# A change to a kernel

A Trainium2 kernel in raw Bass. Each change is traced through the code before it is run; then its result is given, and at the end why.

## The inputs

From the reference program:

~~~python
D_MODEL = 1024
BATCH = 1
SEQ = 512
DEPTH = 2
GRID_W = 64
CTX_LEN = 256
MLA_HEADS = 8
QK_NOPE = 64
QK_ROPE = 32
V_HEAD = 64
Q_LORA = 384
KV_LORA = 256
AXIS_ROPE = QK_ROPE // 2
ROPE_BASE = 10000.0
Q_BLOCK = 128
FNET_GROUPS = 4
FNET_GROUP_W = 64
FNET_W = FNET_GROUPS * FNET_GROUP_W
HYENA_W = 256
HYENA_CONV = 3
FILTER_EMB = 33
FILTER_ORDER = 64
DECAY_TARGET = 1e-2
FAST_DECAY_PCT = 0.3
SLOW_DECAY_PCT = 1.5
MLA_W = MLA_HEADS * V_HEAD
MIX_W = MLA_W + FNET_W + HYENA_W
OFF_Q = 0
OFF_KV = OFF_Q + Q_LORA
OFF_KR = OFF_KV + KV_LORA
OFF_F = OFF_KR + QK_ROPE
OFF_H = OFF_F + FNET_W
IN_W = OFF_H + 3 * HYENA_W
D_FF = 4 * D_MODEL
N_MOD = 6
EPS = 1e-6
N_MIXERS = 2
N_A_LAYERS = (DEPTH + 1) // 2
N_B_LAYERS = DEPTH // 2
HG_EXPAND = 128
HG_HEADS = D_MODEL // HG_EXPAND
HG_KDIM = HG_EXPAND
HG_VDIM = D_MODEL // HG_HEADS
HG_CHUNK = 32
ATT_HEAD_DIM = 128
ATT_HEADS = D_MODEL // ATT_HEAD_DIM
DILATED_GROUPS = ((128, 1), (512, 4), (2048, 16))
ROPE_THETA = 500000.0
def setup_inputs(seed=0):
    out = dict(first_inputs(seed))
    for name, value in second_inputs(seed + 1).items():
        if name != "x":
            out[name + "_2"] = value
    return out
def setup_inputs(seed=0):
    import zlib
    import numpy as np
    out = dict(_drawn_inputs(seed))
    spreads = {}
    factors = {'ctx': 3.389,
     'norm1_g': 2.864,
     'q_norm_g': 8.0,
     'kv_norm_g': 7.142,
     'hy_conv_b': 8.0,
     'hy_b1': 8.0,
     'hy_freq': 8.0,
     'hy_b2': 8.0}
    for name, (base, spread) in spreads.items():
        noise = np.random.default_rng([zlib.crc32(name.encode()), seed]).standard_normal(out[name].shape)
        drawn = base * np.exp(spread * noise) if base else spread * noise
        out[name] = jnp.asarray(drawn.astype(out[name].dtype))
    for name, factor in factors.items():
        out[name] = (out[name] * factor).astype(out[name].dtype)
    return out
~~~

## The kernel

This version passes the check below. Parts that the changes do not touch are left out, as marked.

~~~python
import itertools
import math
from contextlib import ExitStack, contextmanager
import numpy as np
import concourse.bass as bass
from concourse import mybir
F32 = mybir.dt.float32
F32R = mybir.dt.float32r
I32 = mybir.dt.int32
ALU = mybir.AluOpType
ACT = mybir.ActivationFunctionType
AX = mybir.AxisListType.X
P = 128
D = 1024
KD = D // P
LX, LC = 512, 256
T = LX + LC
X_COLS, C_COLS = (0, LX), (LX, T)
DEPTH = 2
EPS = 1e-6
HEADS, NOPE, ROPE, VDIM = 8, 64, 32, 64
QK = NOPE + ROPE
# ... lines 23 to 48 left out
    def __init__(self, nc, name, step=1):
        self.sem = nc.alloc_semaphore(name)
        self.step, self.start, self.sent = step, 0, 0
        self.turn = None
# ... lines 53 to 56 left out
    def at(self, n):
        value = (self.start + n) * self.step
        return value if self.turn is None else value + self.turn[0] * (self.turn[1] * self.step)
# ... lines 60 to 65 left out
class Signals:
# ... lines 67 to 92 left out
        self.landed = signal("landed", "tables_landed", 16)
# ... lines 94 to 116 left out
    def landing(self, name):
        return self.called(name, 16)
# ... lines 119 to 131 left out
    def stage(self, nc, own=False):
        before = list(self.named)
# ... lines 134 to 141 left out
    def loop(self, nc, n, **per_turn):
        before = {s: s.start for s in self.all()}
# ... lines 144 to 157 left out
    def __init__(self, ctx, nc, name, shape):
        self.hi = ctx.enter_context(nc.sbuf_tensor(name + "_hi", shape, F32R))
        self.lo = ctx.enter_context(nc.sbuf_tensor(name + "_lo", shape, F32R))
        self.parts = (self.hi, self.lo)
class SplitAt:
    def __init__(self, nc, name, shape, at):
        size = 4 * shape[1] * shape[2]
        self.hi = nc.alloc_sbuf_tensor_at(name + "_hi", shape, F32R, offset=at)
        self.lo = nc.alloc_sbuf_tensor_at(name + "_lo", shape, F32R, offset=at + size)
        self.parts = (self.hi, self.lo)
class Side:
    def __init__(self, w, s, c0, n, bias):
        self.w, self.s, self.c0, self.n, self.bias = w, s, c0, n, bias
class Unit:
    def __init__(self, src, kt, n, jobs):
        self.src, self.kt, self.n, self.jobs = src, kt, n, jobs
    def place(self, slot):
        return slot[:, 0:self.kt * self.n].rearrange("p (k n) -> p k n", k=self.kt)
    def pieces(self, slot):
        if not isinstance(self.src, tuple):
            return [(self.place(slot), self.src)]
        to = self.place(slot).rearrange("p k (s n) -> p s k n", s=2)
        return [(to[:, s], src) for s, src in enumerate(self.src)]
class Job:
    def __init__(self, w, a, acts, kt, m, n, engine, evac, kind="keep", hidden=None, dst=None, needs=(),
                 after=(), weights_first=True, square=None, where=None, make=None, taken=None, unit=None,
                 ready=None):
        self.where = where
        self.unit, self.ready = unit, ready or {}
        self.make, self.taken = make, taken
        self.w, self.a, self.acts, self.kt, self.m, self.n = w, a, acts, kt, m, n
        self.engine, self.evac, self.kind, self.hidden, self.dst = engine, evac, kind, hidden, dst
        self.needs, self.after, self.weights_first = needs, after, weights_first
        self.square, self.wide, self.sums, self.by_pool, self.slow = square, None, None, False, False
def cut(w, r0, r1, c0, n=UNIT, jobs=()):
    src = w[r0:r1, bass.ds(c0, n)].rearrange("(k p) n -> p k n", p=P)
# ... lines 194 to 197 left out
    for at in itertools.chain((BEFORE,), main):
# ... lines 199 to 213 left out
    def gpsimd(self, pool):
        yield from ()
class Region:
    def __init__(self, S, M, slots, banks):
        self.S, self.M, self.slots, self.banks = S, M, slots, banks
        self.jobs, self.units, self.sides, self.taken = [], [], [], {}
        self.landed, self.loaded = [0] * RING, M.loaded
        M.loaded = 0
        self.held, self.slot_turn = {}, -1
        self.group_of = {}
        self.count = {"act": 0, "dve": 0}
        self.halved, self.n_wide, self.n_sums, self.last_sums = {}, 0, 0, None
        self.n_split = self.n_square = self.turn = self.norms = self.norm_batches = self.posts = self.blocks_split = 0
# ... lines 227 to 263 left out
        self.banks, self.turn = banks, 0
# ... lines 265 to 274 left out
    def wait_done(self, eng, j):
        done = self.S.by_act if j.engine == "act" else self.S.by_dve
        eng.wait_ge(done.sem, done.at(j.nth))
    def sync(self, sp):
        S, M = self.S, self.M
# ... lines 280 to 287 left out
    def products(self, pe, j, k0, k1, base, share, cols=None, ready=None):
        S, M = self.S, self.M
# ... lines 290 to 339 left out
        S = self.S
# ... lines 341 to 352 left out
        S = self.S
# ... lines 354 to 368 left out
        S, M = self.S, self.M
# ... lines 370 to 381 left out
        S, M, unit = self.S, self.M, self.units[u]
        landed = S.weights[u % RING]
# ... lines 384 to 388 left out
        S, M = self.S, self.M
# ... lines 390 to 438 left out
        S, M, unit = self.S, self.M, self.units[u]
# ... lines 440 to 443 left out
        S, M = self.S, self.M
# ... lines 445 to 481 left out
    def emit(self, nc, ahead=()):
        self.M.loaded = len(ahead)
        with self.S.stage(nc) as block:
            @block.sync
            def _(sp):
                weave(self.sync(sp), [s.sync(sp) for s in self.sides])
                for u, unit in enumerate(ahead):
                    sp.wait_ge(self.S.w_lo.sem, self.S.w_lo.at(len(self.units)))
                    for to, src in unit.pieces(self.M.ring[:, u, :]):
                        sp.dma_start(to, src).then_inc(*self.S.weights[u].one)
# ... lines 492 to 503 left out
class NormThread(Thread):
    SUM_BANK = 7
    def __init__(self, R, src, a, b, width, scale, bias, split, start, squares, limit, gains=0, lag=1):
        self.S, self.M, self.src, self.a, self.b, self.width = R.S, R.M, src, a, b, width
        self.scale, self.bias, self.split, self.start, self.squares = scale, bias, split, start, squares
        self.limit, self.gains, self.lag = limit, gains, lag
        self.kk = 1024 // (b - a)
        self.n_batches = KD // self.kk
        self.first, self.batch0 = R.norms, R.norm_batches
        R.norms += 1
        R.norm_batches += self.n_batches if split else 0
        R.sides.append(self)
    def needs(self):
        return {i * self.kk: [(self.S["norm_lo"], self.batch0 + i + 1)] for i in range(self.n_batches)}
    def at(self, step):
        return self.start + min(self.lag + step, self.limit)
# ... lines 520 to 526 left out
        S, M, n = self.S, self.M, self.first
# ... lines 528 to 535 left out
        M, a, b = self.M, self.a, self.b
# ... lines 537 to 542 left out
        S = self.S
# ... lines 544 to 547 left out
    def high_parts(self, act, step, pace=0.5):
        S, a, b = self.S, self.a, self.b
        for i in range(self.n_batches):
# ... lines 551 to 561 left out
            act.activation(self.split.hi[:, ks, a:b], scr, ACT.Copy).then_inc(*S["norm_hi"].one)
    def product(self, dve, i):
        S, a, b = self.S, self.a, self.b
# ... lines 565 to 569 left out
        S = self.S
# ... lines 571 to 574 left out
        S, a, b = self.S, self.a, self.b
# ... lines 576 to 595 left out
    def __init__(self, R, sides, residual_at, *args):
        self.sides, self.wides, self.residual_at = sides, R.n_wide, residual_at
        super().__init__(R, *args)
# ... lines 599 to 601 left out
        S, M, n, a, b = self.S, self.M, self.first, self.a, self.b
# ... lines 603 to 616 left out
        S, M, a, b = self.S, self.M, self.a, self.b
# ... lines 618 to 634 left out
        S, M, a, b = self.S, self.M, self.a, self.b
# ... lines 636 to 652 left out
    def __init__(self, R, y, last, *args):
        self.y, self.last, self.sums = y, last, R.n_sums
        self.post = R.posts
        R.posts += 1
        super().__init__(R, *args)
# ... lines 658 to 660 left out
        S, M, n, a, b = self.S, self.M, self.post, self.a, self.b
# ... lines 662 to 675 left out
        S, M, n = self.S, self.M, self.post
# ... lines 677 to 689 left out
        S, M, n, a, b = self.S, self.M, self.post, self.a, self.b
# ... lines 691 to 702 left out
        S, M, n, a, b = self.S, self.M, self.post, self.a, self.b
# ... lines 704 to 711 left out
        S = self.S
# ... lines 713 to 715 left out
        S, n = self.S, self.post
# ... lines 717 to 735 left out
class LeaveThread(Thread):
    def __init__(self, R, B, dst, border, half, start):
        self.R, self.S, self.M, self.tok, self.dst, self.border, self.start = R, R.S, R.M, B.tokens, dst, border, start
        self.half = half
        self.items = [(2 * half + t, kh) for t in range(2) for kh in range(2)]
        self.banks = (0, 1, 2, 3) if half else (6,) * 4
        self.former = [R.taken[b] for b in self.banks] if half else []
        self.n0 = 4 * half
        R.sides.append(self)
    def engine(self, i):
        return "act" if i % 2 else "dve"
    def kept(self, eng, n):
# ... lines 748 to 751 left out
        S, M = self.S, self.M
        for i, ((t, kh), bank) in enumerate(zip(self.items, self.banks)):
# ... lines 754 to 764 left out
        S, M = self.S, self.M
# ... lines 766 to 768 left out
    def scalar(self, act):
        for i in (1, 3):
            yield self.start + i // 2
            to, src = self.keep(act, i)
            act.activation(to, src, ACT.Copy).then_inc(*self.S["left_by_act"].one)
    def vector(self, dve):
        for i in (0, 2):
            yield self.start + i // 2
            to, src = self.keep(dve, i)
            dve.tensor_copy(to, src).then_inc(*self.S["left_by_dve"].one)
    def sync(self, sp):
        S = self.S
# ... lines 781 to 787 left out
class SplitThread(Thread):
    def __init__(self, R, blocks, split, lo, hi, start, made=()):
        self.made = made
        self.S, self.blocks, self.split, self.lo, self.hi, self.start = R.S, blocks, split, lo, hi, start
        self.first = R.blocks_split
        R.blocks_split += len(blocks)
        R.sides.append(self)
    def needs(self):
        return {k: [(self.S["block_lo"], self.first + n + 1)] for n, (k, _) in enumerate(self.blocks)}
    def scalar(self, act):
# ... lines 798 to 800 left out
        for k, block in self.blocks:
            act.activation(self.split.hi[:, k, self.lo:self.hi], block, ACT.Copy).then_inc(*self.S["block_hi"].one)
    def vector(self, dve):
        S = self.S
# ... lines 805 to 809 left out
class SideThread(Thread):
    TURN_BANKS = (6, 5)
    WIDE = 512
    def __init__(self, R, plan, sw, sa, start, pitch, gains, lag=2, free=()):
        self.S, self.M, self.plan, self.sw, self.sa = R.S, R.M, plan, sw, sa
        self.gains, self.lag, self.free = gains, lag, free
        self.times, self.done = [start], [0]
        for side, _ in plan:
            self.times.append(self.times[-1] + pitch[side.n - 1])
            self.done.append(self.done[-1] + (KD - 1) * side.n)
        self.quiet = []
        R.sides += [self, SideStore(self)]
    def at(self, u, k):
        at = self.times[u] + (self.times[u + 1] - self.times[u]) * k / KD
        for a, b in self.quiet:
            at += b - a if at > a else 0
        return at
# ... lines 827 to 830 left out
    def sync(self, sp):
        S, n = self.S, 4 * len(self.plan)
        for i in range(n):
# ... lines 834 to 841 left out
            elif i >= 2:
                sp.wait_ge(S.side_step.sem, S.side_step.at(self.done[former] + (2 * r + 2) * self.plan[former][0].n))
# ... lines 844 to 847 left out
        S, M = self.S, self.M
# ... lines 849 to 860 left out
    def vector(self, dve):
        S, M = self.S, self.M
        for u, (side, _) in enumerate(self.plan):
            for k in range(KD):
# ... lines 865 to 871 left out
                for c in range(side.n):
# ... lines 873 to 877 left out
                    else:
                        dve.wait_ge(S.side_step.sem, S.side_step.at(self.done[u] + (k - 1) * side.n + c + 1))
# ... lines 880 to 884 left out
    def __init__(self, side):
        self.side = side
    def vector(self, dve):
        S, M, sides = self.side.S, self.side.M, self.side
# ... lines 889 to 906 left out
def feature_jobs(acts, kt, blocks, groups, engine, evac, m=P, k0=0, **more):
# ... lines 908 to 915 left out
def norm(nc, S, M, src, kt, width, groups, out, scale, bias=None, split=None, k0=0, add=None, summed=None):
# ... lines 917 to 919 left out
    with S.stage(nc) as block:
        @block.scalar
        def _(act):
# ... lines 923 to 934 left out
            for k in range(kt if add is None else 0):
# ... lines 936 to 943 left out
                if split:
                    act.wait_ge(S.scaled.sem, S.scaled.at(k + 1))
                    act.activation(split.hi[:, k0 + k, lo:hi], M.f[:, k % 2, 0:w], ACT.Copy).then_inc(*S.hi.one)
# ... lines 947 to 999 left out
def px_cut(io, l, c0, jobs=()):
# ... lines 1001 to 1034 left out
def run_braided(nc, S, threads):
    with S.stage(nc, own=True) as block:
# ... lines 1037 to 1043 left out
        def _(act):
            braid([t.scalar(act) for t in threads])
        @block.vector
        def _(dve):
            braid([t.vector(dve) for t in threads])
        @block.gpsimd
        def _(pool):
            braid([t.gpsimd(pool) for t in threads])
class BankOwners:
    def __init__(self, M):
        self.M, self.owner = M, {}
    def claim(self, pe, bank, *freed):
        for sig, n in self.owner.pop(bank, ()):
            pe.wait_ge(sig.sem, sig.at(n))
        self.owner[bank] = freed
class MixerBuffers:
    def __init__(self, nc, S, M, io, l, base):
        self.nc, self.S, self.M, self.io, self.l = nc, S, M, io, l
        self.banks = BankOwners(M)
        self.last = l == DEPTH - 1
# ... lines 1064 to 1073 stand in the diff
        self.swap = sb("mx_swap", [P, P], 93)
        self.conv = sb("mx_conv", [P, 2, LX], 93.5)
        self.turned = sb("mx_roped", [P, LX], 97.5)
        self.chan = sb("mx_chan", [P, 2 * P], 88)
        self.probs = [M.sq[:, :, :].rearrange("p a n -> p (a n)").rearrange("p (k q) -> p k q", k=6),
                      sb("mx_probs", [P, 6, 2 * P], 80)]
        self.m = sb("mx_m", [P, 2, HY], 86)
        self.flat = M.ps[:, :, :].rearrange("p a b -> p (a b)")
    def tables(self, side, nt):
        def sb(name, shape, kb):
# ... lines 1084 to 1089 stand in the diff
        self.t_in, self.t_ch, self.t_tok, self.before = t_in, t_ch, t_tok, before
        self.tok = sb("mx_tok", [P, self.nt, 2, length], 64)
        self.ab = sb("mx_ab", [P, self.nt, 2, 2, P], 80)
        self.ch0 = before.ch0 + before.nt if before else 0
        self.f0 = before.f0 + 2 if before else 0
        self.landed = 1 + (before is not None)
    def sync(self, sp):
        X, S = self.X, self.X.S
        yield self.t_in
        if not self.before:
            sp.dma_start(X.chan[:, :], X.io["fnet_channels"]).then_inc(*S.landing("channels_landed").one)
        else:
            sp.wait_ge(S["fourier_acc"].sem, S["fourier_acc"].at(self.f0))
        sp.dma_start(self.tok[:, :, :, :], X.io[f"fnet_tokens_{self.length}"])\
            .then_inc(*S.landing("token_tables_landed").one)
    def tensor(self, pe):
        X, S, M, nt, lo = self.X, self.X.S, self.X.M, self.nt, self.lo
        yield self.t_ch
        if not self.before:
            pe.wait_ge(S.landing("channels_landed").sem, S.landing("channels_landed").at(1))
# ... lines 1110 to 1116 left out
        for f in range(2):
# ... lines 1118 to 1128 left out
            mm.then_inc(*S["fourier_acc"].one)
    def vector(self, dve):
        S, M = self.X.S, self.X.M
        yield self.t_ch + 0.5
        if self.before:
            dve.wait_ge(S["fourier_acc"].sem, S["fourier_acc"].at(self.f0))
# ... lines 1135 to 1138 left out
    def scalar(self, act):
        S, M = self.X.S, self.X.M
        for f in range(2):
            yield self.t_tok[f] + 1
            act.wait_ge(S["fourier_acc"].sem, S["fourier_acc"].at(self.f0 + f + 1))
            act.activation(M.p[:, 6 + f, self.lo:self.lo + self.length], M.ps[:, self.banks[f], 0:self.length],
                           ACT.Copy).then_inc(*S["fourier_out"].one)
class LatentThread(Thread):
    def __init__(self, X, t_kv, t_q):
        self.X, self.t_kv, self.t_q = X, t_kv, t_q
        groups = [X_COLS] if X.last else [X_COLS, C_COLS]
        M = X.M
        self.parts = [(3, 2, KV_LORA, [X_COLS, C_COLS], lambda i: M.f[:, i, :], (4, 5), M.rs[:, :], "kv_norm_g"),
                      (0, 3, Q_LORA, groups, lambda i: X.q_squares[:, i, :], (6, 7), M.sq[:, 0, :], "q_norm_g")]
    def scalar(self, act):
        X, S, M = self.X, self.X.S, self.X.M
        yield 0.1
        for k0, n, _, groups, squares, _, _, _ in self.parts:
            w = groups[-1][1]
            for i in range(n):
                act.activation(squares(i)[:, 0:w], M.p[:, k0 + i, 0:w], ACT.Square).then_inc(*S["latent_sq"].one)
        yield self.t_kv + 0.5
        act.preload_act_table_set("natural_log")
        for part, (_, _, width, groups, _, banks, rs, _) in enumerate(self.parts):
# ... lines 1163 to 1170 left out
    def tensor(self, pe):
        X, S, M = self.X, self.X.S, self.X.M
        done = 0
        for part, (_, n, _, groups, squares, banks, _, _) in enumerate(self.parts):
# ... lines 1175 to 1177 left out
            for i in range(n):
                done += 1
                pe.wait_ge(S["latent_sq"].sem, S["latent_sq"].at(done))
# ... lines 1181 to 1184 left out
    def vector(self, dve):
        X, S, M = self.X, self.X.S, self.X.M
        for part, (k0, n, _, groups, _, _, rs, gain) in enumerate(self.parts):
# ... lines 1188 to 1190 left out
            for i in range(n):
                c = M.p[:, k0 + i, 0:w]
                dve.scalar_tensor_tensor(c, c, M.col(gain, X.l, i), rs[:, 0:w], ALU.mult, ALU.mult)\
                    .then_inc(*S["latent"].one)
class ValueThread(Thread):
    BANKS = (2, 3, 4, 5)
    def __init__(self, X, t_in, start):
        self.X, self.t_in, self.start = X, t_in, start
# ... lines 1199 to 1217 stand in the diff
        X, S, M = self.X, self.X.S, self.X.M
        for t in range(T // P):
            yield self.start + 1.8 * (t + 1)
            act.wait_ge(S["values_acc"].sem, S["values_acc"].at(t + 1))
            act.activation(X.v[:, t, :], M.ps[:, self.BANKS[t % 4], :], ACT.Copy).then_inc(*S["values_kept"].one)
class KeyRopeThread(Thread):
    BANK = 6
    def __init__(self, X, t_in, start):
        self.X, self.t_in, self.start = X, t_in, start
    def sync(self, sp):
        X, S = self.X, self.X.S
        yield self.t_in
        landed = S.landing("rope_landed")
        tables = X.io["rope_tables"]
        sp.dma_start(X.swap[:, :], X.io["rope_swap"]).then_inc(*landed.one)
        sp.dma_start(X.rope[NOPE:QK, :, :], tables[NOPE:QK]).then_inc(*landed.one)
        sp.dma_start(X.rope[QK:P, 1, :], tables[NOPE:QK, 1]).then_inc(*landed.one)
    def tensor(self, pe):
        X, S, M = self.X, self.X.S, self.X.M
        yield self.start
        landed = S.landing("rope_landed")
        pe.wait_ge(landed.sem, landed.at(3))
        X.banks.claim(pe, self.BANK, (S["key_rope_part"], 1))
        pe.matmul(M.ps[0:QK, self.BANK, :], X.swap[0:QK, 0:QK], M.p[0:QK, 5, 0:LX], start=True, stop=True)\
            .then_inc(*S["key_swapped"].one)
    def vector(self, dve):
        X, S, M = self.X, self.X.S, self.X.M
        yield self.start + 0.5
        r = slice(NOPE, QK)
        landed = S.landing("rope_landed")
        dve.wait_ge(landed.sem, landed.at(3))
        dve.wait_ge(S["key_swapped"].sem, S["key_swapped"].at(1))
        dve.tensor_tensor(X.turned[r, :], M.ps[r, self.BANK, :], X.rope[r, 1, :], ALU.mult)\
            .then_inc(*S["key_rope_part"].one)
# ... lines 1252 to 1313 stand in the diff
        X, S, M, h = self.X, self.X.S, self.X.M, self.head
        bank, q = self.banks[0], X.q[h % 2]
        scale = 1.0 / math.sqrt(QK)
# ... lines 1317 to 1323 stand in the diff
            dve.wait_ge(S["key_roped"].sem, S["key_roped"].at(4))
        part = S["head_rope_part"]
        dve.scalar_tensor_tensor(X.turned[r, :], M.ps[s, bank, :], scale, X.rope[s, 1, :], ALU.mult, ALU.mult)\
# ... lines 1327 to 1330 left out
        dve.tensor_tensor(q[r, 0:LX], q[r, 0:LX], X.turned[r, :], ALU.add).then_inc(*S["head_roped"].one)
class QueryWeights(Thread):
    def __init__(self, X, t_in):
        self.X, self.t_in = X, t_in
    def sync(self, sp):
        X, S = self.X, self.X.S
        yield self.t_in
        for k in range(3):
            src = X.io["w_uq"][X.l][k * P:(k + 1) * P, :].rearrange("p (h n) -> p h n", n=QK)
            sp.dma_start(X.wq[:, k, :, 0:QK], src).then_inc(*S.landing("w_uq_landed").one)
    def gpsimd(self, pool):
        X, S = self.X, self.X.S
        yield self.t_in + 1
        landed = S.landing("w_uq_landed")
# ... lines 1345 to 1347 left out
        for half in range(2):
            to, src = slice(8 * half, 8 * half + 8), slice(8 - 8 * half, 16 - 8 * half)
            o = pool.tensor_copy(halves(QK)[:, :, :, to], halves(NOPE)[:, :, :, src])
        o.then_inc(*S["w_uq_swapped"].one)
class AttendThread(Thread):
    S_BANK, T_BANK, Y_BANK = 0, 3, 5
    def __init__(self, X, start, width):
        self.X, self.start, self.width = X, start, width
        self.units = []
        for h in range(HEADS):
            self.units += [(h, i * 2 * P, 0, T) for i in range(2)] + ([] if X.last else [(h, LX, LX, LC)])
    def at(self, u, inside):
        return self.start + u * self.width + inside
# ... lines 1361 to 1363 left out
    def tensor(self, pe):
        X, S, M, units = self.X, self.X.S, self.X.M, self.units
        t_ps = X.flat[:, self.T_BANK * 512:self.T_BANK * 512 + T]
        def scores(u):
            h, q0, k0, w = units[u]
            if u == 0:
                for bank in (0, 1, 2):
                    X.banks.claim(pe, bank)
                pe.wait_ge(S["key_roped"].sem, S["key_roped"].at(4))
# ... lines 1373 to 1377 left out
            for i in range(2):
                a = 0
                while a < w:
# ... lines 1381 to 1387 stand in the diff
            w = units[u][3]
            n = 2 * u + i
            pe.wait_ge(S.probs.sem, S.probs.at(n + 1))
            if n:
                pe.wait_ge(S.probs_t.sem, S.probs_t.at(n))
            else:
                for bank in (3, 4):
                    X.banks.claim(pe, bank)
# ... lines 1396 to 1398 left out
        def values(u):
            h, _, k0, w = units[u]
# ... lines 1401 to 1403 left out
            else:
                X.banks.claim(pe, self.Y_BANK)
                pe.wait_ge(S["values_kept"].sem, S["values_kept"].at(T // P))
            for j in range(w // P):
                mm = pe.matmul(M.ps[0:VDIM, self.Y_BANK, 0:2 * P], X.v[:, k0 // P + j, h * VDIM:(h + 1) * VDIM],
# ... lines 1409 to 1420 left out
    def scalar(self, act):
        X, S, M, units = self.X, self.X.S, self.X.M, self.units
        t_ps = X.flat[:, self.T_BANK * 512:self.T_BANK * 512 + T]
        def keep(u, i):
# ... lines 1425 to 1428 left out
            if i == 0 and u == 1:
                act.wait_ge(S["fourier_acc"].sem, S["fourier_acc"].at(2 if X.last else 4))
            act.activation(X.probs[u % 2][:, 0:w // P, i * P:(i + 1) * P],
                           t_ps[:, 0:w].rearrange("p (k q) -> p k q", q=P), ACT.Copy).then_inc(*S.probs_t.one)
# ... lines 1433 to 1452 left out
    def vector(self, dve):
        X, S, M, units = self.X, self.X.S, self.X.M, self.units
# ... lines 1455 to 1468 left out
        def store(u):
# ... lines 1470 to 1472 left out
            if h >= 4 and u % X.per_head == 0 and h % 2 == 0:
                dve.wait_ge(S["hyena_out"].sem, S["hyena_out"].at(2 if X.last else 4))
# ... lines 1475 to 1488 left out
class HyenaThread(Thread):
    def __init__(self, X, sb, lo, length, t_in, t_conv, t_z, t_f, t_b, before=None):
        self.X, self.lo, self.length, self.nt, self.before = X, lo, length, length // P, before
# ... lines 1492 to 1506 left out
    def sync(self, sp):
        X, S = self.X, self.X.S
# ... lines 1509 to 1511 left out
        landed = S.landing("hyena_tables_landed")
# ... lines 1513 to 1515 left out
        sp.wait_ge(S["fourier_acc"].sem, S["fourier_acc"].at(2 if X.last else 4))
        if self.before:
            sp.wait_ge(S["hyena_mixed"].sem, S["hyena_mixed"].at(self.f0))
        sp.dma_start(self.kf[:, :, :, :], X.filters[X.l, self.length]).then_inc(*S.landing("hyena_kf_landed").one)
    def tensor(self, pe):
        X, S, M, nt, length = self.X, self.X.S, self.X.M, self.nt, self.length
# ... lines 1522 to 1529 left out
        for f in range(nt):
            yield self.t_f[f]
            bank = 6 + f % 2
            if f == 0:
                landed = S.landing("hyena_tables_landed")
                pe.wait_ge(landed.sem, landed.at(4 if self.before else 2))
# ... lines 1536 to 1555 left out
        S, M = self.X.S, self.X.M
# ... lines 1557 to 1565 left out
        X, S, M, n = self.X, self.X.S, self.X.M, self.length
# ... lines 1567 to 1573 left out
    def vector(self, dve):
        X, S, M = self.X, self.X.S, self.X.M
# ... lines 1576 to 1583 left out
        dve.wait_ge(S["fourier_acc"].sem, S["fourier_acc"].at(2 if X.last else 4))
# ... lines 1585 to 1592 left out
        for f in range(self.nt):
            yield self.t_f[f] + 3.5
            if f == 0:
                landed = S.landing("hyena_kf_landed")
                dve.wait_ge(landed.sem, landed.at(2 if self.before else 1))
                dve.wait_ge(S["fourier_acc"].sem, S["fourier_acc"].at(2 if X.last else 4))
# ... lines 1599 to 1604 left out
            k0, k1 = self.kf[:, f, 0, :], self.kf[:, f, 1, :]
# ... lines 1606 to 1627 left out
class AheadThread(Thread):
    def __init__(self, X, units, start, after=None):
        self.X, self.units, self.start, self.after = X, units, start, after
    def sync(self, sp):
        X = self.X
# ... lines 1633 to 1635 left out
        for u, unit in enumerate(self.units):
            for to, src in unit.pieces(X.M.ring[:, u, :]):
                sp.dma_start(to, src).then_inc(*X.S.weights[u].one)
        X.M.loaded = len(self.units)
def mixers(nc, S, M, io, l):
    with ExitStack() as ctx:
        base = (nc.sbuf_base + 31) // 32 * 32
        ctx.enter_context(nc.sbuf_tensor(f"mixer_slab{l}", [P, int(MIX_KB * 256)], F32))
        X = MixerBuffers(nc, S, M, io, l, base)
        X.base, X.heads, X.filters = base, [], M.filters
        both = not X.last
        T0, W = (54.0, 11.0) if both else (46.0, 10.5)
        fill = lambda u, inside=0: T0 + u * W + 6.7 + inside
        tables = X.tables("x", LX // P)
        fx = FourierThread(X, tables, 0, LX, (0, 1, 2, 3), 0, 0, (10.5, 17.4))
# ... lines 1651 to 1657 stand in the diff
                             [fill(7), fill(8)])
            some = X.tables("c", LC // P)
            fc = FourierThread(X, some, LX, LC, (6, 7), 17.5, 48.5, (50.5, 52), fx)
            hc = HyenaThread(X, some, LX, LC, (fill(9), fill(9, 1)), 28, fill(10), [fill(11), fill(11, 1.7)],
                             [fill(13), fill(13, 1.7)], hx)
            threads += [hx, fc, hc]
        else:
            threads.append(HyenaThread(X, tables, 0, LX, (3, 18), 13, fill(0),
                                       [fill(1), fill(1, 3.4), fill(3), fill(3, 3.4)], [fill(5), fill(7)]))
        threads.append(AheadThread(X, square_cuts(io["w_out"][l])[:2], 60))
        run_braided(nc, S, threads)
# ... lines 1669 to 1682 left out
        M.y = self.at("second_y", [P, KD, LX], 112)
        scr = self.at("second_scr", [P, 2, 1024], 128)
        M.scr = [scr[:, i, :] for i in range(2)]
        M.resets = self.at("resets", [P, LX], 136)
        M.causal = self.at("causal", [P, P], 138)
# ... lines 1688 to 1696 left out
    def at(self, name, shape, n, dtype=F32):
        return self.nc.alloc_sbuf_tensor_at(name, shape, dtype, offset=self.kb(n))
SIDES_IN, SIDES_LATE = range(4, 10), range(10, 12)
SIDE_PITCH = 5.4, 5.2
def first_layer(nc, S, M, io, l, B=None):
    last = l == DEPTH - 1
# ... lines 1703 to 1751 left out
    with ExitStack() as ctx:
# ... lines 1753 to 1766 left out
        else:
            sw = ctx.enter_context(nc.sbuf_tensor("side_w0", [P, 2, 2, wide], F32))
            more = ctx.enter_context(nc.sbuf_tensor("side_a0", [P, 2, wide], F32))
# ... lines 1770 to 1857 left out
class RotaryTableThread(Thread):
    def __init__(self, R, B, io, start, free):
        self.S, self.M, self.B, self.io, self.start, self.free = R.S, R.M, B, io, start, free
        R.sides.append(self)
    def sync(self, sp):
# ... lines 1863 to 1866 left out
        sp.dma_start(B.positions[:, :], io["positions_2"].to_broadcast([ROT, LX])).then_inc(*S.landing("positions_landed").one)
        sp.dma_start(B.rot_params[:, :], io["rot_params"]).then_inc(*S.landing("positions_landed").one)
        sp.dma_start(M.resets[:, :], io["chunk_resets"]).then_inc(*S.landing("chunk_tables_landed").one)
        sp.dma_start(M.causal[:, :], io["chunk_causal"]).then_inc(*S.landing("chunk_tables_landed").one)
# ... lines 1871 to 1901 left out
class RecurrenceThread(Thread):
    N_CHUNKS = LX // CHUNK
    def __init__(self, R, B, n, jobs, mix, tail):
        self.R, self.S, self.M, self.B, self.n, self.jobs, self.mix, self.tail = R, R.S, R.M, B, n, jobs, mix, tail
        self.former = [R.taken[b] for b in range(3, BANKS) if n == 0 and b in R.taken]
        self.norms = R.norms
        R.sides.append(self)
# ... lines 1909 to 1965 left out
    def high_part(self, act, n):
        S, B = self.S, self.B
        act.wait_ge(S["rec_y"].sem, S["rec_y"].at(n + 1))
        act.activation(self.mix.hi[:, n, :], B.rn, ACT.Copy).then_inc(*S["rec_hi"].one)
    def sigmoid(self, act, i, to):
# ... lines 1971 to 1974 left out
        act.activation(to, self.M.ps[:, j.bank, :], ACT.Sigmoid).then_inc(*S["rec_sig"].one)
    def scalar(self, act):
# ... lines 1977 to 1996 left out
        act.activation(B.ket, M.ps[:, 3, :], ACT.Copy).then_inc(*S["rec_ket"].one)
# ... lines 1998 to 2072 left out
    def __init__(self, nc, M, at):
        names = ("sg", "kk", "b", "eb", "nb", "ke", "qs", "gs")
        made = [nc.alloc_sbuf_tensor_at("r_" + n, [P, LX], F32, offset=at + 2048 * i) for i, n in enumerate(names)]
        self.sg, self.kk, self.b, self.eb, self.nb, self.ke, self.qs, self.gs = (m[:, :] for m in made)
        self.st = nc.alloc_sbuf_tensor_at("r_st", [P, LX // CHUNK, P], F32, offset=at + 2048 * len(names))
        f, sq = (t[:, :, :].rearrange("p a b -> p (a b)") for t in (M.f, M.sq))
        self.sqs, self.rn, self.vf = (f[:, i * LX:(i + 1) * LX] for i in range(3))
        self.at, self.ket, self.v = (sq[:, i * LX:(i + 1) * LX] for i in range(3))
# ... lines 2081 to 2110 left out
class DilatedThread(Thread):
    STEPS, ITEMS = 6, 4
    def __init__(self, R, B, n, ends, k_jobs, following):
        self.R, self.S, self.M, self.B, self.n, self.ends, self.k_jobs = R, R.S, R.M, B, n, ends, k_jobs
        self.following = following
        self.s_ps = R.M.ps[:, 3:5, :].rearrange("p a b -> p (a b)")[:, 0:T]
        self.t_ps = R.M.ps[:, 5:7, :].rearrange("p a b -> p (a b)")[:, 0:T]
        self.y_ps = R.M.ps[:, 7, :]
        self.former = [R.taken[b] for b in range(3, BANKS) if n == 0 and b in R.taken]
        R.sides.append(self)
    def at(self, u, inside=0):
        ends = self.following if self.following else [self.ends[-1]] * self.STEPS
        return ends[u] + (0 if self.following else inside)
# ... lines 2124 to 2172 left out
    def scalar(self, act):
        S, M, base = self.S, self.M, self.n * self.ITEMS
        for u in range(self.ITEMS + 1):
            yield self.at(u)
            if u >= 1:
                i = u - 1
                act.wait_ge(S.turned.sem, S.turned.at(base + i + 1))
                act.activation(M.sq[:, i % 2, :], self.t_ps, ACT.Copy).then_inc(*S.probs_t.one)
# ... lines 2181 to 2213 left out
    def __init__(self, attended):
        self.attended = attended
# ... lines 2216 to 2220 left out
    def __init__(self, attended):
        self.attended = attended
# ... lines 2223 to 2239 left out
    def __init__(self, R, dst, src, start):
        self.R, self.dst, self.src, self.start, self.batches = R, dst, src, start, R.norm_batches
        R.sides.append(self)
# ... lines 2243 to 2248 left out
    def __init__(self, nc, at, v_at, mask_at):
        def sb(name, shape, offset):
            return nc.alloc_sbuf_tensor_at("d_" + name, shape, F32, offset=offset)
        size = 2 * GROUPS2 * LX * 4
        self.qk = [sb(f"qk{b}", [P, 2 * GROUPS2, LX], at + b * size) for b in range(2)]
        self.vf = sb("vf", [P, 2, LX], at + 2 * size)
        self.swp = sb("swp", [ROT, 2, LX], at + 2 * size + 4096)
        self.v = [sb(f"v{b}", [P, GROUPS2, 4, P], v_at + b * 6144) for b in range(2)]
        self.masks = sb("masks", [P, 4 * LX + 2 * P], mask_at)
def dilated(R, io, h, B, normed):
# ... lines 2259 to 2308 left out
    last = []
# ... lines 2310 to 2322 left out
def second_network(nc, S, M, io, R, B, entered):
# ... lines 2324 to 2368 left out
    def ffn(l, normed):
# ... lines 2370 to 2424 left out
        threads = []
# ... lines 2426 to 2454 left out
class Memory:
    def __init__(self, nc, ctx):
        def sb(name, shape, dt=F32):
            return ctx.enter_context(nc.sbuf_tensor(name, shape, dt))
# ... lines 2459 to 2507 left out
    def gpsimd(self, pool):
        S, M = self.X.S, self.X.M
        yield -3
        pool.memset(self.rows[:, :, :], 0.0).then_inc(*S["rows_cleared"].one)
        pool.memset(M.ones[:, :], 1.0)
        pool.memset(M.eps[:, :], EPS)
        pool.memset(M.eps_squared[:, :], EPS * EPS)
        pool.memset(M.nmax[:, :], 0.0).then_inc(*S["constants"].one)
# ... lines 2516 to 2558 left out
    def __init__(self, X, rows, start, pitch, n):
        self.X, self.rows, self.start, self.pitch, self.n = X, rows, start, pitch, n
    def at(self, u):
        return self.start + u * self.pitch
# ... lines 2563 to 2622 left out
    def __init__(self, X, start):
        self.X, self.start = X, start
# ... lines 2625 to 2643 left out
    def __init__(self, X, lb, start):
        self.X, self.lb, self.start = X, lb, start
# ... lines 2646 to 2665 left out
    def __init__(self, X, start, pitch):
        self.X, self.start, self.pitch = X, start, pitch
        M = X.M
        self.tok = [t[:, :, :].rearrange("p a n -> p (a n)")[:, 0:D] for t in (M.f, M.sq)]
# ... lines 2670 to 2714 left out
    def __init__(self, nc, ctx, S, io, length):
        nt = length // P
        self.length, self.nt, self.io, self.S = length, nt, io, S
        sb = lambda name, shape: ctx.enter_context(nc.sbuf_tensor(f"{name}{length}", shape, F32))
        self.emb, self.decay = sb("emb", [EMB, length]), sb("decay", [P, nt, 2 * HY])
        self.tk = sb("tk", [P, nt, 2, length // 2])
        self.emb_landed, self.landed = S.landing(f"filter_emb_{length}"), S.landing(f"filter_tables_{length}")
# ... lines 2722 to 2858 left out
    def __init__(self, S, M, io):
        self.S, self.M, self.io, self.banks = S, M, io, BankOwners(M)
class StoredThread(Thread):
    def __init__(self, X, at, n):
        self.X, self.at, self.n = X, at, n
# ... lines 2864 to 2981 left out
~~~

## The check

Each version is built for the chip and then run in the instruction-level simulator with its race detector on. The run must end, and the outputs must be finite and agree with the reference within bounds. A version can fail by a data race, a semaphore race, a deadlock, NaN or inf, wrong values, a read of memory that it has not written, or a refusal by the build. The simulator fills memory that was never written with NaN and refuses most reads of bytes that still belong to an earlier tile.

## Change 1, to the kernel above

~~~diff
--- before.py
+++ after.py
@@ -1064,10 +1064,11 @@
         self.per_head = 2 if self.last else 3
         def sb(name, shape, kb):
             return nc.alloc_sbuf_tensor_at(f"{name}{l}", shape, F32, offset=base + int(1024 * kb))
-        self.wkv = sb("mx_wkv", [P, 2, HEADS, P], 0)
+        self.wkv = sb("mx_wkv", [P, 2, 2, HEADS * NOPE], 0)
         self.wq = sb("mx_wq", [P, 3, HEADS, P], 8)
         self.q = [sb(f"mx_q{b}_", [P, T], 20 + 6 * b) for b in range(2)]
         self.k = [sb(f"mx_k{b}_", [P, T], 23 + 6 * b) for b in range(2)]
+        self.k.append(nc.alloc_sbuf_tensor_at(f"mx_k2_{l}", [P, T], F32, offset=M.slab + THIRD_KEY))
         self.v = sb("mx_v", [P, T // P, HEADS * VDIM], 32)
         self.q_squares = sb("mx_qsq", [P, 3, T], 32)
         self.rope = sb("mx_rope", [P, 2, LX], 89)
@@ -1084,6 +1085,7 @@
             return self.nc.alloc_sbuf_tensor_at(f"{name}{self.l}{side}", shape, F32, offset=self.base + int(1024 * kb))
         return sb
 MIX_KB = 99.5
+THIRD_KEY = 44 * 1024
 class FourierThread(Thread):
     def __init__(self, X, sb, lo, length, banks, t_in, t_ch, t_tok, before=None):
         self.X, self.lo, self.length, self.nt, self.banks = X, lo, length, length // P, banks
@@ -1199,19 +1201,22 @@
     def sync(self, sp):
         X, S = self.X, self.X.S
         yield self.t_in
-        src = X.io["w_ukv"][X.l].rearrange("(k p) (h n) -> p k h n", p=P, n=P)
-        sp.dma_start(X.wkv[:, :, :, :], src).then_inc(*S.landing("w_ukv_landed").one)
+        for k in range(2):
+            src = X.io["w_ukv"][X.l][k * P:(k + 1) * P, :].rearrange("p (h s n) -> p h s n", s=2, n=NOPE)
+            for s in range(2):
+                to = X.wkv[:, k, s, :].rearrange("p (h n) -> p h n", n=NOPE)
+                sp.dma_start(to, src[:, :, s, :]).then_inc(*S.landing("w_ukv_landed").one)
     def tensor(self, pe):
         X, S, M = self.X, self.X.S, self.X.M
         yield self.start
         landed = S.landing("w_ukv_landed")
-        pe.wait_ge(landed.sem, landed.at(1))
+        pe.wait_ge(landed.sem, landed.at(4))
         pe.wait_ge(S["latent"].sem, S["latent"].at(2))
         for t in range(T // P):
             bank = self.BANKS[t % 4]
             X.banks.claim(pe, bank, (S["values_kept"], t + 1))
             for k in range(2):
-                mm = pe.matmul(M.ps[:, bank, :], M.p[:, 3 + k, t * P:(t + 1) * P], X.wkv[:, k, :, NOPE:P],
+                mm = pe.matmul(M.ps[:, bank, :], M.p[:, 3 + k, t * P:(t + 1) * P], X.wkv[:, k, 1, :],
                                start=k == 0, stop=k == 1)
             mm.then_inc(*S["values_acc"].one)
     def scalar(self, act):
@@ -1252,62 +1257,88 @@
         key = M.p[r, 5, 0:LX]
         dve.tensor_tensor(key, key, X.rope[r, 0, :], ALU.mult).then_inc(*S["key_rope_part"].one)
         dve.wait_ge(S["key_rope_part"].sem, S["key_rope_part"].at(2))
-        for k in X.k:
+        for k in X.k[:2]:
             dve.tensor_tensor(k[r, 0:LX], key, X.turned[r, :], ALU.add).then_inc(*S["key_roped"].one)
             dve.tensor_copy(k[r, LX:T], M.p[r, 5, LX:T]).then_inc(*S["key_roped"].one)
+class ThirdKeyThread(Thread):
+    def __init__(self, X, start):
+        self.X, self.start = X, start
+    def gpsimd(self, pool):
+        X, S = self.X, self.X.S
+        r = slice(NOPE, QK)
+        yield self.start
+        pool.wait_ge(S["w_uq_swapped"].sem, S["w_uq_swapped"].at(1))
+        pool.wait_ge(S["key_roped"].sem, S["key_roped"].at(2))
+        pool.wait_ge(S["fourier_acc"].sem, S["fourier_acc"].at(2))
+        pool.tensor_copy(X.k[2][r, :], X.k[0][r, :]).then_inc(*S["third_key_roped"].one)
 class HeadThread(Thread):
     def __init__(self, X, head, start, banks):
         self.X, self.head, self.start, self.banks = X, head, start, banks
-        self.n_act = 3 if X.last else 4
+        self.keys = head % 2 == 0
+        kept, accs = ((5, 1) if X.last else (6, 2)), ((3, 1) if X.last else (3, 2))
+        before = lambda n: head // 2 * sum(n) + head % 2 * n[0]
+        self.kept, self.n_kept = before(kept), kept[head % 2]
+        self.accs = before(accs)
         X.heads.append(self)
     def needs(self):
         S, h = self.X.S, self.head
-        return [(S["head_kept"], self.n_act * (h + 1)), (S["head_roped"], h + 1)]
+        more = [(S["third_key_roped"], 1)] if h == 2 else []
+        return [(S["head_kept"], self.kept + self.n_kept), (S["head_roped"], h + 1)] + more
     def freed(self, eng):
         X = self.X
         if self.head >= 2:
             eng.wait_ge(X.S.scores.sem, X.S.scores.at(X.per_head * (self.head - 1)))
+    def key_part(self, pe, bank, a, b):
+        X, M, h = self.X, self.X.M, self.head
+        for k in range(2):
+            mm = pe.matmul(M.ps[:, bank, 0:b - a], X.wkv[:, k, 0, h * NOPE:(h + 2) * NOPE], M.p[:, 3 + k, a:b], start=k == 0,
+                           stop=k == 1)
+        return mm
     def tensor(self, pe):
         X, S, M, h = self.X, self.X.S, self.X.M, self.head
         a, b, c = self.banks
-        done = self.n_act * h
         yield self.start
         if h == 0:
             pe.wait_ge(S["latent"].sem, S["latent"].at(5))
             pe.wait_ge(S["w_uq_swapped"].sem, S["w_uq_swapped"].at(1))
-        X.banks.claim(pe, a, (S["head_kept"], done + 1), (S["head_rope_part"], 2 * h + 2))
+        X.banks.claim(pe, a, (S["head_kept"], self.kept + 1), (S["head_rope_part"], 2 * h + 2))
         for k in range(3):
             mm = pe.matmul(M.ps[:, a, :], X.wq[:, k, h, :], M.p[:, k, 0:LX], start=k == 0, stop=k == 2)
         mm.then_inc(*S["head_acc"].one)
-        X.banks.claim(pe, b, (S["head_kept"], done + 2))
-        for k in range(2):
-            mm = pe.matmul(M.ps[0:NOPE, b, :], X.wkv[:, k, h, 0:NOPE], M.p[:, 3 + k, 0:LX], start=k == 0, stop=k == 1)
-        mm.then_inc(*S["head_acc"].one)
-        X.banks.claim(pe, c, (S["head_kept"], done + self.n_act))
-        for k in range(2):
-            mm = pe.matmul(M.ps[0:NOPE, c, 0:LC], X.wkv[:, k, h, 0:NOPE], M.p[:, 3 + k, LX:T], start=k == 0,
-                           stop=k == 1)
+        if self.keys:
+            X.banks.claim(pe, b, (S["head_kept"], self.kept + 3))
+            self.key_part(pe, b, 0, LX).then_inc(*S["head_acc"].one)
+        if self.keys or not X.last:
+            X.banks.claim(pe, c, (S["head_kept"], self.kept + self.n_kept))
+        if self.keys:
+            mm = self.key_part(pe, c, LX, T)
         if not X.last:
             for k in range(3):
                 mm = pe.matmul(M.ps[0:QK, c, LC:2 * LC], X.wq[:, k, h, 0:QK], M.p[:, k, LX:T], start=k == 0,
                                stop=k == 2)
-        mm.then_inc(*S["head_acc"].one)
+        if self.keys or not X.last:
+            mm.then_inc(*S["head_acc"].one)
     def scalar(self, act):
         X, S, M, h = self.X, self.X.S, self.X.M, self.head
         a, b, c = self.banks
-        q, k = X.q[h % 2], X.k[h % 2]
+        q, keys = X.q[h % 2], [X.k[h % 3], X.k[(h + 1) % 3]]
         kept = S["head_kept"]
         scale = 1.0 / math.sqrt(QK)
         yield self.start + 2.7
         self.freed(act)
-        act.wait_ge(S["head_acc"].sem, S["head_acc"].at(3 * h + 1))
+        act.wait_ge(S["head_acc"].sem, S["head_acc"].at(self.accs + 1))
         act.activation(q[0:NOPE, 0:LX], M.ps[0:NOPE, a, :], ACT.Copy, scale=scale).then_inc(*kept.one)
-        yield self.start + 4.5
-        act.wait_ge(S["head_acc"].sem, S["head_acc"].at(3 * h + 2))
-        act.activation(k[0:NOPE, 0:LX], M.ps[0:NOPE, b, :], ACT.Copy).then_inc(*kept.one)
-        yield self.start + 6.5
-        act.wait_ge(S["head_acc"].sem, S["head_acc"].at(3 * h + 3))
-        act.activation(k[0:NOPE, LX:T], M.ps[0:NOPE, c, 0:LC], ACT.Copy).then_inc(*kept.one)
+        if self.keys:
+            yield self.start + 4.5
+            act.wait_ge(S["head_acc"].sem, S["head_acc"].at(self.accs + 2))
+            for n, k in enumerate(keys):
+                act.activation(k[0:NOPE, 0:LX], M.ps[n * NOPE:(n + 1) * NOPE, b, :], ACT.Copy).then_inc(*kept.one)
+        yield self.start + (6.5 if self.keys else 4.5)
+        if self.keys or not X.last:
+            act.wait_ge(S["head_acc"].sem, S["head_acc"].at(self.accs + (3 if self.keys else 2)))
+        if self.keys:
+            for n, k in enumerate(keys):
+                act.activation(k[0:NOPE, LX:T], M.ps[n * NOPE:(n + 1) * NOPE, c, 0:LC], ACT.Copy).then_inc(*kept.one)
         if not X.last:
             act.activation(q[0:QK, LX:T], M.ps[0:QK, c, LC:2 * LC], ACT.Copy, scale=scale).then_inc(*kept.one)
     def vector(self, dve):
@@ -1317,7 +1348,7 @@
         r, s = slice(NOPE, QK), slice(QK, P)
         yield self.start + 2.7
         self.freed(dve)
-        dve.wait_ge(S["head_acc"].sem, S["head_acc"].at(3 * h + 1))
+        dve.wait_ge(S["head_acc"].sem, S["head_acc"].at(self.accs + 1))
         if h:
             dve.wait_ge(S["head_roped"].sem, S["head_roped"].at(h))
         else:
@@ -1381,7 +1412,7 @@
                     at = i * w + a
                     n = min(w - a, 512 - at % 512)
                     mm = pe.matmul(X.flat[:, at:at + n], X.q[h % 2][0:QK, q0 + i * P:q0 + (i + 1) * P],
-                                   X.k[h % 2][0:QK, k0 + a:k0 + a + n], start=True, stop=True)
+                                   X.k[h % 3][0:QK, k0 + a:k0 + a + n], start=True, stop=True)
                     a += n
             mm.then_inc(*S.scores.one)
         def turn(u, i):
@@ -1651,7 +1682,8 @@
         threads = [fx, ValueThread(X, 1, 24.3), QueryWeights(X, 2), KeyRopeThread(X, 1.5, 34.6), LatentThread(X, 4, 6.6)]
         starts = [35.5, 42] + [fill(X.per_head * (j - 1)) for j in range(2, HEADS)]
         for j, at in enumerate(starts):
-            threads.append(HeadThread(X, j, at, (3, 4, 5) if j == 0 else (6, 7, 6)))
+            threads.append(HeadThread(X, j, at, (3, 4, 5) if j == 0 else ((6, 7, 6) if j % 2 == 0 else (6, 7, 7))))
+        threads.append(ThirdKeyThread(X, 40))
         threads.append(AttendThread(X, T0, W))
         if both:
             hx = HyenaThread(X, tables, 0, LX, (3, 18), 13, fill(0), [fill(u) for u in (1, 2, 4, 5)],
~~~

### Trace

1. The diff, hunk by hunk.
   - `X.wkv` changes shape to `[P, 2, 2, 512]` at 0 KiB, and a third key `mx_k2_` of `[P, T]` goes at `M.slab + THIRD_KEY`.
   - `THIRD_KEY = 44 * 1024`.
   - ValueThread issues four DMAs on `w_ukv_landed`, waits `at(4)`, and reads `X.wkv[:, k, 1, :]`.
   - Key rope writes only `X.k[:2]`. ThirdKeyThread copies rope rows on gpsimd and signals `third_key_roped`.
   - HeadThread: even heads make two heads' keys, with new counts for `head_kept` and `head_acc`. Vector waits `self.accs + 1`.
   - Attend reads `X.k[h % 3]`.
   - Odd heads get banks (6, 7, 7), and ThirdKeyThread(X, 40) is added.

2. Size of `wkv`. Old: 2·8·128·4 = 8192 bytes. New: 2·2·512·4 = 8192 bytes. It still ends at 8 KiB, where `mx_wq` starts. No overlap.

3. Layout of the DMA. For each k, the source rows `k*P:(k+1)*P` have 1024 columns, viewed as (h 8, s 2, n 64). `src[:, :, s, :]` is [128, 8, 64], and the destination `"p (h n) -> p h n"` is also [128, 8, 64]. s=0 is the 64 nope columns and s=1 the 64 value columns, which matches the old `0:NOPE` and `NOPE:P`. Partition stays dim 0 and the last dim is contiguous. The values matmul has 512 output columns, one bank, in the h-major order that attend reads with `h * VDIM`. Correct.

4. Does the shared landing semaphore admit an early pass? `landing` has step 16, so four DMAs give 64 and `at(4)` asks for 64. The Trainium skill's DMA page warns that intermediate values of a shared semaphore say nothing. Only the full sum is waited on here. Heads read `wkv` on the same PE after the value thread (24.3 against 35.5), so that wait covers them.

5. Which buffer does each head use? Even head h writes `[X.k[h % 3], X.k[(h + 1) % 3]]`. h=0: k0, k1. h=2: k2, k0. h=4: k1, k2. h=6: k0, k1. Readers `h % 3`: 0→0, 1→1, 2→2, 3→0, 4→1, 5→2, 6→0, 7→1. All match.

6. Does a write overtake a reader? `freed` waits for scores `per_head * (head - 1)`. h=2 waits for head 0, the last reader of k0. h=4 waits for heads 0 to 2, covering k1 (head 1) and k2 (head 2). h=6 waits for heads 0 to 4, covering k0 (head 3) and k1 (head 4). Queries alternate on two buffers under the same wait: head h needs head h-2 finished. Closed by `freed`.

7. Can that wait deadlock? Head 2 starts at `fill(per_head)`, T0 + per_head·W + 6.7, after the last head-0 unit's scores are placed on PE. Head 6 starts in head 5's first unit, after head 4's scores. The awaited scores do not depend on the later head. No cycle.

8. Counts of `head_kept`. With both groups, an even head makes q, two x keys, two c keys and c query, 6; an odd head makes 2. Last layer: 5 and 1. This equals `kept`. `before`: h=3, both: 1·8 + 6 = 14, that is 6+2+6. h=7, last: 3·6 + 5 = 23, then +1 = 24, equal to 4·6. `accs` with (3, 2) or (3, 1): even heads increment after a, b, c; odd heads after a and, if not last, c. An odd head's second wait is `accs + 2`. Matches.

9. PSUM claims. Even h≥2: bank 6 freed by `kept + 1` and rope part `2h + 2`; bank 7 by `kept + 3`, both x copies; then c=6 waits for the first owner and is freed at `kept + n_kept`. Odd: 6, then 7, whose previous owner was popped and waited for. Last odd: no claim of c and no write there. Head 0 uses 3, 4, 5, and attend claims those before use. Does ACT's read of bank 7 meet a PE write? The claim at `kept + 3` covers both partition halves.

10. Accumulation in bank c. The key groups finish in columns 0:256 before the query group starts in 256:512. The later start clears bits, not data, as the Trainium skill's PSUM page states, and nothing more is accumulated in the key columns.

11. Operands. `key_part` loads 128 weight columns, `h * 64:(h + 2) * 64`, at most 384:512. Output is `ps[:, bank, 0:512]` or `0:256`. Each ACT copy of the keys takes 64 partitions starting at 0 or 64 and writes from 0. The rope code that remains also moves 32 partitions between different starts (96 to 64), so such a shift is legal for DVE; for ACT the skill does not forbid it, and both starts are quadrant aligned.

12. Rope rows of k2. Pool copies rows 64:96 for all 768 columns from `k[0]`. DVE's first two `key_roped` increments are exactly k0's x and k0's c writes, so `at(2)` covers them; DVE is FIFO. SBUF only, as Pool requires. Source and destination share partitions 64:96. PE's first read of k2 is head 2, whose `needs` adds `third_key_roped` 1; head 5 follows on PE. Later writes to k0 touch rows 0:64 only. Total `key_roped` remains 4, matching the two `at(4)` waits.

13. Who else uses the 3072 bytes at `M.slab + 45056`? Pool waits for `fourier_acc` 2, and ACT first writes there only after head 0's scores. The slab's contents, and the hyena buffers, are in left-out lines, so later users of the range cannot be checked. Nothing printed touches that range.

14. Attend's consumption of `needs()` is in left-out lines; the returned shape, a list of (signal, count), is unchanged. Head 3's x key was counted under head 2's `head_kept`, below head 3's threshold of 16.

15. Weighing. Layout, rotation, counts, claims and rope ordering all close. The riskiest new access is k2 in the slab: its producers are closed by `third_key_roped`, `head_kept` and `freed`, while its address rests on unseen lines. A race or foreign data there is the only remaining suspicion. The forecast is a pass.

Verdict before the run: it passes the check (chance of passing: 77 in 100).

### Result

The version passed the check. It also gave the right result on a Trainium2 chip.

## Why change 1 passed

A near version failed with a data race:

~~~text
RaceCondition: Serialization hazard (Pool instruction with Q7 core 4 reading SBUF partitions 64-79 then Pool instruction with Q7 core 0 reading SBUF partitions 64-79): the earlier instruction is Pool instruction #11 and engine Pool is only synchronized with Pool instructions through #9 when the current instruction issues; two Q7 cores both reading, or both writing, the same 16 SBUF partitions at the same time can corrupt data and hang the Pool engine (seen on trn2 hardware). Make the Pool engine wait for the earlier instruction's completion before it issues the current one.
Earlier instruction:
[cut]
~~~

From that version to this one:

~~~diff
--- before.py
+++ after.py
@@ -1268,4 +1268,5 @@
         r = slice(NOPE, QK)
         yield self.start
+        pool.wait_ge(S["w_uq_swapped"].sem, S["w_uq_swapped"].at(1))
         pool.wait_ge(S["key_roped"].sem, S["key_roped"].at(2))
         pool.wait_ge(S["fourier_acc"].sem, S["fourier_acc"].at(2))
@@ -1412,5 +1413,5 @@
                     n = min(w - a, 512 - at % 512)
                     mm = pe.matmul(X.flat[:, at:at + n], X.q[h % 2][0:QK, q0 + i * P:q0 + (i + 1) * P],
-                                   X.k[h % 2][0:QK, k0 + a:k0 + a + n], start=True, stop=True)
+                                   X.k[h % 3][0:QK, k0 + a:k0 + a + n], start=True, stop=True)
                     a += n
             mm.then_inc(*S.scores.one)
~~~

The easiest place to break was the Pool queue. `ThirdKeyThread` adds `pool.tensor_copy(X.k[2][r, :], X.k[0][r, :])` with `r = slice(NOPE, QK)`, an operand that starts at partition 64. By the message's rule, Q7 cores are counted from the operand's start partition, so core 0 reads partitions 64-79. The `QueryWeights` copies on the same queue end in `o.then_inc(*S["w_uq_swapped"].one)`; they likely span all partitions, so their core 4 reads 64-79 too.

The line that keeps them apart is `pool.wait_ge(S["w_uq_swapped"].sem, S["w_uq_swapped"].at(1))`. The near version lacks it: Pool was known complete only through #9 when the new copy issued, and the message names earlier Pool instruction #11, likely the last swap copy. Waits on `key_roped` and `fourier_acc` concern DVE and PE work and do not order Pool with itself.

The near version also read `X.k[h % 2]` in attend, while the heads write by `h % 3`. Head 2's keys would then be read from the wrong buffer. The message does not concern that line; its separate effect is not run. In this version, `freed` guards reuse of the three buffers, and `needs` adds `third_key_roped` for head 2.

The trace in hindsight. The forecast was right, but no step tested the hazard that the near version met. Step 12 treats the Pool copy against its DVE producer, its PE reader and its legality, and never quotes the `w_uq_swapped` wait or looks at the earlier Pool copies. Steps 5 and 6 correctly closed the buffer rotation, including `h % 3`.

Step 13 holds in "ACT first writes there only after head 0's scores": `freed` for head 2 waits for `per_head * 1` scores, which is all of head 0. Pool may write k2 earlier, after its own waits, which include `fourier_acc` 2, as the step also says.

Steps 13 and 14 rested on left-out lines. The pass settles the doubt about the slab range for this check and the chip run.

To carry over. When a change adds a Pool compute instruction whose operand starts at another partition than earlier Pool work, check for a wait on that earlier work's completion semaphore. Waits on other engines' semaphores do not order the Q7 cores with each other unless they imply that completion.
